# A change to a kernel

A Trainium2 kernel in Tile. Each change is traced through the code before it is run; then its result is given, and at the end why.

## The inputs

From the reference program:

~~~python
D_MODEL = 1024
BATCH = 1
SEQ = 512
DEPTH = 1
DEC_BATCH = 1
DEC_SEQ = 32
PAST_LEN = 256
CHUNK = 64
N_META = 16
D_FF = 2816
D_CONV = 1024
CONV_WIDTH = 3
N_HEADS = 16
QK_NOPE = 64
QK_ROPE = 32
QK_DIM = QK_NOPE + QK_ROPE
V_HEAD = 64
Q_LORA = 384
KV_LORA = 128
ROPE_THETA = 10000.0
RMS_EPS = 1e-6
Q_BLOCK = 128
NEG_INF = -1e30
COL_SIZES = (D_CONV, D_CONV, D_CONV, Q_LORA, KV_LORA, QK_ROPE, D_MODEL, D_MODEL)
D_IN_ALL = sum(COL_SIZES)
kernel_name = "hybrid_shortconv_mla_macaron_stream_step"
_drawn_inputs = setup_inputs
def setup_inputs(seed: int = 0) -> dict:
    key = jax.random.key(seed)
    ks = jax.random.split(key, 32)
    f32 = jnp.float32
    def nrm(k, shape, scale):
        return jax.random.normal(k, shape, f32) * scale
    def gain(k, dim):
        return 1.0 + 0.02 * jax.random.normal(k, (DEPTH, dim), f32)
    return {
        "x_prompt": nrm(ks[0], (BATCH, SEQ, D_MODEL), 1.0),
        "x_sample": nrm(ks[1], (DEC_BATCH, DEC_SEQ, D_MODEL), 1.0),
        "cache_conv": nrm(ks[2], (DEPTH, DEC_BATCH, CONV_WIDTH - 1, D_CONV), 1.0),
        "cache_kv_latent": nrm(ks[3], (DEPTH, DEC_BATCH, PAST_LEN, KV_LORA), 1.0),
        "cache_k_rope": nrm(ks[4], (DEPTH, DEC_BATCH, PAST_LEN, QK_ROPE), 1.0),
        "meta_tokens": nrm(ks[5], (N_META, D_MODEL), 1.0),
        "ffn1_norm": gain(ks[6], D_MODEL),
        "ffn1_w_gate": nrm(ks[7], (DEPTH, D_MODEL, D_FF), D_MODEL ** -0.5),
        "ffn1_w_up": nrm(ks[8], (DEPTH, D_MODEL, D_FF), D_MODEL ** -0.5),
        "ffn1_w_down": nrm(ks[9], (DEPTH, D_FF, D_MODEL), D_FF ** -0.5),
        "mix_norm": gain(ks[10], D_MODEL),
        "w_in_all": nrm(ks[11], (DEPTH, D_MODEL, D_IN_ALL), D_MODEL ** -0.5),
        "conv_w": nrm(ks[12], (DEPTH, CONV_WIDTH, D_CONV), CONV_WIDTH ** -0.5),
        "w_conv_out": nrm(ks[13], (DEPTH, D_CONV, D_MODEL), D_CONV ** -0.5),
        "q_a_norm": gain(ks[14], Q_LORA),
        "w_uq": nrm(ks[15], (DEPTH, Q_LORA, N_HEADS * QK_DIM), Q_LORA ** -0.5),
        "kv_a_norm": gain(ks[16], KV_LORA),
        "w_ukv": nrm(ks[17], (DEPTH, KV_LORA, N_HEADS * (QK_NOPE + V_HEAD)), KV_LORA ** -0.5),
        "q_norm": gain(ks[18], QK_DIM),
        "k_norm": gain(ks[19], QK_DIM),
        "w_mla_out": nrm(ks[20], (DEPTH, N_HEADS * V_HEAD, D_MODEL), (N_HEADS * V_HEAD) ** -0.5),
        "w_out_all": nrm(ks[21], (DEPTH, D_MODEL, D_MODEL), D_MODEL ** -0.5),
        "ffn2_norm": gain(ks[22], D_MODEL),
        "ffn2_w_gate": nrm(ks[23], (DEPTH, D_MODEL, D_FF), D_MODEL ** -0.5),
        "ffn2_w_up": nrm(ks[24], (DEPTH, D_MODEL, D_FF), D_MODEL ** -0.5),
        "ffn2_w_down": nrm(ks[25], (DEPTH, D_FF, D_MODEL), D_FF ** -0.5),
    }
def setup_inputs(seed=0):
    import zlib
    import numpy as np
    out = dict(_drawn_inputs(seed))
    spreads = {}
    factors = {'ffn1_norm': 4.803,
     'q_a_norm': 8.0,
     'kv_a_norm': 2.746,
     'q_norm': 8.0,
     'k_norm': 8.0,
     'ffn2_norm': 7.95,
     'cache_conv': 3.876}
    for name, (base, spread) in spreads.items():
        noise = np.random.default_rng([zlib.crc32(name.encode()), seed]).standard_normal(out[name].shape)
        drawn = base * np.exp(spread * noise) if base else spread * noise
        out[name] = __import__('jax').numpy.asarray(drawn.astype(out[name].dtype))
    for name, factor in factors.items():
        out[name] = (out[name] * factor).astype(out[name].dtype)
    return out
~~~

## The kernel

This version passes the check below.

~~~python
from contextlib import ExitStack
import numpy as np
import concourse.bacc as bacc
import concourse.bass as bass
import concourse.tile as tile
from concourse import mybir
from concourse._compat import with_exitstack
from concourse.bass_utils import run_bass_kernel_spmd
from concourse.masks import make_identity
F32 = mybir.dt.float32
F32R = mybir.dt.float32r
I32 = mybir.dt.int32
AF = mybir.ActivationFunctionType
ALU = mybir.AluOpType
AX = mybir.AxisListType
PSUM = bass.MemoryType.PSUM
DRAM = bass.MemoryType.DRAM
P = 128
D = 1024
KD = D // P
META, SAMP, SEQ, PAST = 16, 32, 512, 256
MS = META + SAMP
T = MS + SEQ
L = SAMP + SEQ
FF = 2816
NF = FF // P
HEADS, NOPE, ROPE, QK, VD = 16, 64, 32, 96, 64
HALF = ROPE // 2
QLORA, KVL = 384, 128
KQ = QLORA // P
EPS = 1e-6
CHUNK = 64
NQ = SEQ // P
G = 4
NG = HEADS // G
OB, OC, OV = 0, D, 2 * D
OQ = 3 * D
OKV = OQ + QLORA
OGC = OKV + KVL + ROPE
OGM = OGC + D
KEYS = PAST + SAMP + META + SEQ
KP = PAST + SAMP
QP = 96
QW = QP + SAMP + SEQ
NEG = -1e30
WMAX = 1152
@with_exitstack
def encoder_step(ctx: ExitStack, tc: tile.TileContext, i, o, dbg=None):
    nc = tc.nc
    V, S, PE, GP = nc.vector, nc.scalar, nc.tensor, nc.gpsimd
    def dma(out, in_):
        return nc.sync.dma_start(out, in_)
    def f(ap):
        return ap.bitcast(F32)
    gp = ctx.enter_context(tc.tile_pool(name="glob", bufs=1))
    wp = ctx.enter_context(tc.tile_pool(name="wts", bufs=3))
    dp = ctx.enter_context(tc.tile_pool(name="spill", bufs=1, space=DRAM))
    ident = gp.tile([P, P], F32, tag="ident", name="ident")
    make_identity(nc, ident)
    ones = gp.tile([P, 1], F32, tag="ones", name="ones")
    GP.memset(ones, 1.0)
    cT = gp.tile([P, 72], F32, tag="cT", name="cT")
    gkv = gp.tile([P, KVL], F32, tag="gkv", name="gkv")
    cs = gp.tile([P, 5, 2, HALF], F32, tag="cs", name="cs")
    xh = gp.tile([P, KD, T], F32R, tag="xh", name="xh")
    xl = gp.tile([P, KD, T], F32R, tag="xl", name="xl")
    r1 = gp.tile([P, 5], F32, tag="r1", name="r1")
    r2 = gp.tile([P, 5], F32, tag="r2", name="r2")
    r3 = gp.tile([P, 5], F32, tag="r3", name="r3")
    gqk = gp.tile([P, 2], F32, tag="gqk", name="gqk")
    y_dram = dp.tile([KD, P, T], F32, tag="y_dram", name="y_dram")
    cy_dram = dp.tile([KD, P, L], F32, tag="cy_dram", name="cy_dram")
    at_dram = dp.tile([KD, P, L], F32, tag="at_dram", name="at_dram")
    G1, GM, G2, GQA, CW, CC = 0, 8, 16, 24, 27, 51
    def split(hi, lo, src):
        S.copy(hi, src)
        V.tensor_sub(lo, src, f(hi))
    def wblock(srcs):
        raw = wp.tile([P, WMAX], F32, tag="wr", name="wr")
        hi = wp.tile([P, WMAX], F32R, tag="wh", name="wh")
        lo = wp.tile([P, WMAX], F32R, tag="wl", name="wl")
        pos = 0
        views = []
        for src in srcs:
            k, c = src.shape[0] // P, src.shape[1]
            dma(
                raw[:, pos : pos + k * c].rearrange("p (k c) -> p k c", c=c),
                src.rearrange("(k p) c -> p k c", p=P),
            )
            views.append(
                tuple(
                    t[:, pos : pos + k * c].rearrange("p (k c) -> p k c", c=c)
                    for t in (hi, lo)
                )
            )
            pos += k * c
        split(hi[:, :pos], lo[:, :pos], raw[:, :pos])
        return views
    def mm3(out, a, b, start, stop):
        PE.matmul(out, a[0], b[0], start=start, stop=False)
        PE.matmul(out, a[0], b[1], start=False, stop=False)
        PE.matmul(out, a[1], b[0], start=False, stop=stop)
    def rsqrt(pool, out, v, n, tag):
        sh = list(v.shape)
        a = pool.tile(sh, F32, tag=tag + "a", name=tag + "a")
        b = pool.tile(sh, F32, tag=tag + "b", name=tag + "b")
        V.tensor_scalar(
            out.bitcast(I32), v.bitcast(I32), -0.5, 1597463007.0, op0=ALU.mult, op1=ALU.add
        )
        for _ in range(3):
            V.tensor_mul(a, out, out)
            V.scalar_tensor_tensor(b, a, -0.5, v, op0=ALU.mult, op1=ALU.mult)
            V.scalar_tensor_tensor(out, b, 1.5, out, op0=ALU.add, op1=ALU.mult)
    def spread(psum, rstd, R, n_ms, meta_first):
        for t in range(5):
            ps = psum.tile([P, 512], F32, tag="acc", name="spread")
            n = P if t < 4 else n_ms
            PE.matmul(
                ps[:, :n],
                rstd[:n, t : t + 1].to_broadcast([n, P]),
                ident[:n, :n],
                start=True,
                stop=True,
            )
            if t < 4:
                V.tensor_copy(R[:, MS + t * P : MS + (t + 1) * P], ps[:, :P])
            elif meta_first:
                V.tensor_copy(R[:, :MS], ps[:, :MS])
            else:
                V.tensor_copy(R[:, META:MS], ps[:, :SAMP])
                if n_ms > SAMP:
                    V.tensor_copy(R[:, :META], ps[:, SAMP:MS])
    def halves(ap, lo=0):
        n = (T - lo) // 2
        return ap[:, lo:].rearrange("p (h n) -> p h n", n=n)
    def ffn(pool, psum, wg, wu, wd, lo, y, R, chunks, done):
        n = (T - lo) // 2
        Rv = halves(R, lo)
        cols = [slice(lo + j * n, lo + (j + 1) * n) for j in range(2)]
        f0 = 0
        for c, nf in enumerate(chunks):
            ah = pool.tile([P, max(chunks), T], F32R, tag="ah", name="ah")
            al = pool.tile([P, max(chunks), T], F32R, tag="al", name="al")
            for j in range(nf):
                fc = slice((f0 + j) * P, (f0 + j + 1) * P)
                acc = []
                for w in (wg, wu):
                    ((wh, wl),) = wblock([w[:, fc]])
                    ps = psum.tile([P, 2, 512], F32, tag="acc", name="gu")
                    for k in range(KD):
                        for q in range(2):
                            mm3(
                                ps[:, q, :n],
                                (wh[:, k], wl[:, k]),
                                (xh[:, k, cols[q]], xl[:, k, cols[q]]),
                                k == 0,
                                k == KD - 1,
                            )
                    acc.append(ps)
                tg = pool.tile([P, 2, n], F32, tag="tg", name="tg", bufs=2)
                V.tensor_mul(tg, acc[0][:, :, :n], Rv)
                sg = pool.tile([P, 2, n], F32, tag="sg", name="sg", bufs=2)
                S.activation(sg, tg, AF.Silu)
                tu = pool.tile([P, 2, n], F32, tag="tu", name="tu", bufs=2)
                V.tensor_mul(tu, acc[1][:, :, :n], Rv)
                V.tensor_mul(tu, tu, sg)
                S.copy(halves(ah[:, j], lo), tu)
                V.tensor_sub(halves(al[:, j], lo), tu, f(halves(ah[:, j], lo)))
            for m in range(KD):
                ((wh, wl),) = wblock([wd[f0 * P : (f0 + nf) * P, m * P : (m + 1) * P]])
                ps = psum.tile([P, 2, 512], F32, tag="acc", name="dn")
                for j in range(nf):
                    for q in range(2):
                        mm3(
                            ps[:, q, :n],
                            (wh[:, j], wl[:, j]),
                            (ah[:, j, cols[q]], al[:, j, cols[q]]),
                            j == 0,
                            j == nf - 1,
                        )
                V.scalar_tensor_tensor(
                    halves(y[:, m], lo), ps[:, :, :n], 0.5, halves(y[:, m], lo),
                    op0=ALU.mult, op1=ALU.add,
                )
                if c == len(chunks) - 1:
                    done(m)
            f0 += nf
    def gained(m, ysrc, gain, lo, sq, tmp):
        g = cT[:, gain + m : gain + m + 1]
        S.activation(xh[:, m, lo:], ysrc, AF.Identity, scale=g)
        V.scalar_tensor_tensor(
            xl[:, m, lo:], ysrc, g, f(xh[:, m, lo:]), op0=ALU.mult, op1=ALU.subtract
        )
        if m == 0:
            GP.tensor_mul(sq[:, lo:], ysrc, ysrc)
        else:
            GP.tensor_mul(tmp[:, lo:], ysrc, ysrc)
            GP.tensor_add(sq[:, lo:], sq[:, lo:], tmp[:, lo:])
    def norm_stats(pool, psum, sq, rstd, meta):
        ps = psum.tile([P, 2, 512], F32, tag="acc", name="stat")[:, 0]
        ms = pool.tile([P, 5], F32, tag="ms", name="ms")
        V.memset(ms, 1.0)
        for t in range(4):
            PE.matmul(
                ps[:, t : t + 1], sq[:, MS + t * P : MS + (t + 1) * P], ones,
                start=True, stop=True,
            )
        if meta:
            sqm = pool.tile([P, MS], F32, tag="sqm", name="sqm")
            GP.tensor_copy(sqm[:, :SAMP], sq[:, META:MS])
            GP.tensor_copy(sqm[:, SAMP:], sq[:, :META])
            PE.matmul(ps[:MS, 4:5], sqm, ones, start=True, stop=True)
        else:
            PE.matmul(ps[:SAMP, 4:5], sq[:, META:MS], ones, start=True, stop=True)
        V.tensor_scalar(ms[:, :4], ps[:, :4], 1.0 / D, EPS, op0=ALU.mult, op1=ALU.add)
        n = MS if meta else SAMP
        V.tensor_scalar(ms[:n, 4:5], ps[:n, 4:5], 1.0 / D, EPS, op0=ALU.mult, op1=ALU.add)
        rsqrt(pool, rstd, ms, 5, "nr")
    def spread2(psum, rstd, R, n=MS):
        for t in range(5):
            if t % 2 == 0:
                ps = psum.tile([P, 2, 512], F32, tag="acc", name="spread")
            m = P if t < 4 else n
            PE.matmul(
                ps[:, t % 2, :m], rstd[:m, t : t + 1].to_broadcast([m, P]), ident[:m, :m],
                start=True, stop=True,
            )
            if t < 4:
                V.tensor_copy(R[:, MS + t * P : MS + (t + 1) * P], ps[:, t % 2, :P])
            else:
                V.tensor_copy(R[:, META:MS], ps[:, t % 2, :SAMP])
                if n > SAMP:
                    V.tensor_copy(R[:, :META], ps[:, t % 2, SAMP:MS])
    kvt = gp.tile([P, 5, KVL + ROPE], F32, tag="kvt", name="kvt")
    R1 = gp.tile([P, T], F32, tag="R", name="R1", bufs=2)
    with ExitStack() as es:
        pool = es.enter_context(tc.tile_pool(name="ffn1", bufs=1))
        y = pool.tile([P, KD, T], F32, tag="y", name="y")
        R2 = gp.tile([P, T], F32, tag="R", name="R2", bufs=2)
        yms = pool.tile([P, KD, MS], F32, tag="yms", name="yms")
        sq = pool.tile([P, T], F32, tag="sq", name="sq")
        tmp = pool.tile([P, T], F32, tag="sqt", name="sqt")
        with tc.tile_pool(name="ps0", bufs=8, space=PSUM) as psum:
            xp = pool.tile([P, 4, D], F32, tag="ah", name="xp")
            xm = pool.tile([P, D], F32, tag="al", name="xm")
            craw = pool.tile([P, P], F32, tag="craw", name="craw")
            for s, n, r in (
                (i["ffn1_norm"], 8, G1), (i["mix_norm"], 8, GM), (i["ffn2_norm"], 8, G2),
                (i["q_a_norm"], 3, GQA),
            ):
                dma(craw[r : r + n], s.rearrange("o (k p) -> (o k) p", p=P))
            dma(craw[CW : CW + 24], i["conv_w"].rearrange("o j (k p) -> (o j k) p", p=P))
            dma(craw[CC : CC + 16], i["cache_conv"].rearrange("o b j (k p) -> (o b j k) p", p=P))
            dma(xm[:META], i["meta_tokens"])
            dma(xm[META:MS], i["x_sample"][0])
            for t in range(4):
                dma(xp[:, t], i["x_prompt"][0, t * P : (t + 1) * P])
            qkr = pool.tile([2, QK], F32, tag="qkr", name="qkr")
            dma(qkr[0:1], i["q_norm"])
            dma(qkr[1:2], i["k_norm"])
            dma(gkv, i["kv_a_norm"].to_broadcast([P, KVL]))
            dma(cs, i["c_rope"])
            ps = psum.tile([P, 512], F32, tag="acc", name="pc")
            PE.transpose(ps[:, : CC + 16], craw[: CC + 16], ident[: CC + 16, : CC + 16])
            V.tensor_copy(cT[:, : CC + 16], ps[:, : CC + 16])
            ps = psum.tile([P, 512], F32, tag="acc", name="pc")
            PE.transpose(ps[:QK, :2], qkr, ident[:2, :2])
            V.tensor_copy(gqk[:QK], ps[:QK, :2])
            ss = pool.tile([P, 5], F32, tag="ss", name="ss")
            V.memset(ss, 1.0)
            for q in range(2):
                c0, c1 = ((0, 304), (304, 560))[q]
                for k in range(KD):
                    ps = psum.tile([P, 512], F32, tag="acc", name="px")
                    kc = slice(k * P, (k + 1) * P)
                    if q == 0:
                        PE.transpose(ps[:, :MS], xm[:MS, kc], ident[:MS, :MS])
                    for j in range(2):
                        t = 2 * q + j
                        off = MS + t * P - c0
                        PE.transpose(ps[:, off : off + P], xp[:, t, kc], ident)
                    src = ps[:, : c1 - c0]
                    g = cT[:, G1 + k : G1 + k + 1]
                    S.activation(xh[:, k, c0:c1], src, AF.Identity, scale=g)
                    V.scalar_tensor_tensor(
                        xl[:, k, c0:c1], src, g, f(xh[:, k, c0:c1]),
                        op0=ALU.mult, op1=ALU.subtract,
                    )
                    V.tensor_copy(y[:, k, c0:c1], src)
            for t in range(5):
                junk = pool.tile([P, D], F32, tag="junk", name="junk")
                src = xp[:, t] if t < 4 else xm[:MS]
                n = P if t < 4 else MS
                S.activation(junk[:n], src, AF.Square, accum_out=ss[:n, t : t + 1])
            ms = pool.tile([P, 5], F32, tag="ms", name="ms")
            V.tensor_scalar(ms, ss, 1.0 / D, EPS, op0=ALU.mult, op1=ALU.add)
            rsqrt(pool, r1, ms, 5, "nr")
            spread(psum, r1, R1, MS, True)
        with tc.tile_pool(name="ps1", bufs=4, space=PSUM) as psum:
            def done(m):
                dma(y_dram[m], y[:, m])
                V.tensor_copy(yms[:, m, :SAMP], y[:, m, META:MS])
                V.tensor_copy(yms[:, m, SAMP:], y[:, m, :META])
                gained(m, y[:, m], GM, 0, sq, tmp)
            ffn(
                pool, psum, i["ffn1_w_gate"][0], i["ffn1_w_up"][0], i["ffn1_w_down"][0],
                0, y, R1, (8, 8, 6), done,
            )
            norm_stats(pool, psum, sq, r2, True)
            wkv = pool.tile([P, KD, KVL + ROPE], F32, tag="wkv", name="wkv")
            dma(wkv, i["w_in_all"][0, :, OKV:OGC].rearrange("(k p) c -> p k c", p=P))
            for k in range(KD):
                V.tensor_scalar_mul(wkv[:, k], wkv[:, k], cT[:, GM + k : GM + k + 1])
            V.memset(kvt[:, 4], 0.0)
            for t in range(5):
                if t % 2 == 0:
                    ps = psum.tile([P, 2, 512], F32, tag="acc", name="kv")
                n = P if t < 4 else MS
                out = ps[:n, t % 2, : KVL + ROPE]
                for k in range(KD):
                    lhs = y[:, k, MS + t * P : MS + (t + 1) * P] if t < 4 else yms[:, k]
                    PE.matmul(out, lhs, wkv[:, k], start=k == 0, stop=k == KD - 1)
                S.copy(kvt[:n, t], out)
            spread2(psum, r2, R2)
    with ExitStack() as es:
        pool = es.enter_context(tc.tile_pool(name="mix", bufs=1))
        psum = es.enter_context(tc.tile_pool(name="ps2", bufs=3, space=PSUM))
        def acc():
            return psum.tile([P, 512], F32, tag="acc", name="acc")
        def tps():
            return psum.tile([P, 512], F32, tag="t", name="t")
        RR = pool.tile([P, T], F32, tag="RR", name="RR")
        GP.tensor_mul(RR, R2, R2)
        sqw = pool.tile([P, 7 * G * NOPE], F32, tag="sqw", name="sqw", bufs=1)
        kpe = pool.tile([P, 7, ROPE], F32, tag="kpe", name="kpe")
        pc = pool.tile([P, 2, KVL], F32, tag="pc", name="pc")
        dma(pc, i["cache_kv_latent"][0, 0].rearrange("(t p) c -> p t c", p=P))
        dma(kpe[:, 5:7], i["cache_k_rope"][0, 0].rearrange("(t p) c -> p t c", p=P))
        V.tensor_mul(kvt, kvt, r2[:, :, None].to_broadcast([P, 5, KVL + ROPE]))
        kv = kvt[:, :, :KVL]
        sqk = sqw[:, : 5 * KVL].rearrange("p (t c) -> p t c", c=KVL)
        V.tensor_mul(sqk, kv, kv)
        sk = pool.tile([P, 5], F32, tag="sk", name="sk")
        rk5 = pool.tile([P, 5], F32, tag="rk5", name="rk5")
        V.reduce_sum(sk, sqk, axis=AX.X)
        V.tensor_scalar(sk, sk, 1.0 / KVL, EPS, op0=ALU.mult, op1=ALU.add)
        rsqrt(pool, rk5, sk, 5, "kr")
        V.tensor_mul(kv, kv, rk5[:, :, None].to_broadcast([P, 5, KVL]))
        V.tensor_mul(kv, kv, gkv[:, None, :].to_broadcast([P, 5, KVL]))
        dma(o[3][0, 0, META:].rearrange("(t p) c -> p t c", p=P), kvt[:, :4, :KVL])
        dma(o[3][0, 0, :META], kvt[SAMP:MS, 4, :KVL])
        dma(o[6][0, 0], kvt[:SAMP, 4, :KVL])
        def rope(x1, x2, cos, sin, y1, y2, shape):
            n = int(np.prod(shape[1:]))
            tmp = []
            for j, (a, b) in enumerate(((x1, cos), (x2, sin), (x2, cos), (x1, sin))):
                t = pool.tile([P, 5 * G * HALF], F32, tag=f"rt{j}", name="rt")
                t = t[:, :n]
                if len(shape) == 4:
                    t = t.rearrange("p (a b c) -> p a b c", b=shape[2], c=shape[3])
                else:
                    t = t.rearrange("p (a c) -> p a c", c=shape[2])
                GP.tensor_mul(t, a, b)
                tmp.append(t)
            GP.tensor_sub(y1, tmp[0], tmp[1])
            GP.tensor_add(y2, tmp[2], tmp[3])
        rope(
            kvt[:, :, KVL : KVL + HALF], kvt[:, :, KVL + HALF :], cs[:, :, 0], cs[:, :, 1],
            kpe[:, :5, :HALF], kpe[:, :5, HALF:], [P, 5, HALF],
        )
        dma(o[4][0, 0, META:].rearrange("(t p) c -> p t c", p=P), kpe[:, :4])
        dma(o[4][0, 0, :META], kpe[SAMP:MS, 4])
        dma(o[7][0, 0], kpe[:SAMP, 4])
        ssr = pool.tile([P, 7], F32, tag="ssr", name="ssr")
        sqr = pool.tile([P, 7, ROPE], F32, tag="sqr", name="sqr")
        V.tensor_mul(sqr, kpe, kpe)
        V.reduce_sum(ssr, sqr, axis=AX.X)
        kvh = pool.tile([P, 7 * P], F32R, tag="kvh", name="kvh")
        kvl = pool.tile([P, 7 * P], F32R, tag="kvl", name="kvl")
        V.memset(f(kvh[:, 512:640]), 0.0)
        V.memset(f(kvl[:, 512:640]), 0.0)
        ps = tps()
        for t in range(4):
            PE.transpose(ps[:, t * P : (t + 1) * P], kvt[:, t, :KVL], ident)
        split(kvh[:, :512], kvl[:, :512], ps)
        ps = tps()
        PE.transpose(ps[:, :MS], kvt[:MS, 4, :KVL], ident[:MS, :MS])
        for t in range(2):
            PE.transpose(ps[:, P + t * P : P + (t + 1) * P], pc[:, t], ident)
        split(kvh[:, 512 : 512 + MS], kvl[:, 512 : 512 + MS], ps[:, :MS])
        split(kvh[:, 640:896], kvl[:, 640:896], ps[:, P : 3 * P])
        qh = pool.tile([P, KQ, L], F32R, tag="qh", name="qh")
        ql = pool.tile([P, KQ, L], F32R, tag="ql", name="ql")
        sqq = pool.tile([P, L], F32, tag="sqq", name="sqq")
        NL = L // 2
        for m in range(KQ):
            ((wh, wl),) = wblock([i["w_in_all"][0, :, OQ + m * P : OQ + (m + 1) * P]])
            g = cT[:, GQA + m : GQA + m + 1]
            for q in range(2):
                ps = acc()[:, :NL]
                c = slice(q * NL, (q + 1) * NL)
                x = slice(META + q * NL, META + (q + 1) * NL)
                for k in range(KD):
                    mm3(ps, (wh[:, k], wl[:, k]), (xh[:, k, x], xl[:, k, x]), k == 0, k == KD - 1)
                S.activation(qh[:, m, c], ps, AF.Identity, scale=g)
                V.scalar_tensor_tensor(
                    ql[:, m, c], ps, g, f(qh[:, m, c]), op0=ALU.mult, op1=ALU.subtract
                )
                if m == 0:
                    S.activation(sqq[:, c], ps, AF.Square)
                else:
                    S.activation(sqw[:, c], ps, AF.Square)
                    GP.tensor_add(sqq[:, c], sqq[:, c], sqw[:, c])
        ps = tps()
        for t in range(4):
            PE.matmul(
                ps[:, t : t + 1], sqq[:, SAMP + t * P : SAMP + (t + 1) * P], ones,
                start=True, stop=True,
            )
        PE.matmul(ps[:SAMP, 4:5], sqq[:, :SAMP], ones, start=True, stop=True)
        mq = pool.tile([P, 5], F32, tag="mq", name="mq")
        rq = pool.tile([P, 5], F32, tag="rq", name="rq")
        rq2 = pool.tile([P, 5], F32, tag="rq2", name="rq2")
        V.memset(mq, 1.0)
        V.scalar_tensor_tensor(
            mq[:, :4], ps[:, :4], 1.0 / QLORA, r2[:, :4], op0=ALU.mult, op1=ALU.mult
        )
        V.scalar_tensor_tensor(
            mq[:SAMP, 4:5], ps[:SAMP, 4:5], 1.0 / QLORA, r2[:SAMP, 4:5],
            op0=ALU.mult, op1=ALU.mult,
        )
        V.tensor_mul(mq, mq, r2)
        V.tensor_scalar_add(mq, mq, EPS)
        rsqrt(pool, rq, mq, 5, "kr")
        V.tensor_mul(rq, rq, r2)
        V.tensor_mul(rq2, rq, rq)
        gs = pool.tile([P, 1], F32, tag="gs", name="gs")
        V.scalar_tensor_tensor(
            gs[:QK], gqk[:QK, 0:1], QK ** -0.5, gqk[:QK, 1:2], op0=ALU.mult, op1=ALU.mult
        )
        KR = QK + 4
        kTh = pool.tile([P, KEYS], F32R, tag="kTh", name="kTh")
        kTl = pool.tile([P, KEYS], F32R, tag="kTl", name="kTl")
        qTh = pool.tile([P, QW], F32R, tag="qTh", name="qTh")
        qTl = pool.tile([P, QW], F32R, tag="qTl", name="qTl")
        cm = sqw[QK:KR, : KEYS + QW]
        dma(cm, i["c_mask"])
        S.copy(kTh[QK:KR], cm[:, :KEYS])
        S.copy(qTh[QK:KR], cm[:, KEYS:])
        V.memset(f(kTl[QK:KR]), 0.0)
        V.memset(f(qTl[QK:KR]), 0.0)
        V.memset(f(qTh[:QK, :QP]), 0.0)
        V.memset(f(qTl[:QK, :QP]), 0.0)
        NV = [META + (t + 1) * P for t in range(NQ)]
        PO = [sum(NV[:t]) + 32 * t for t in range(NQ)]
        pw = pool.tile([P, sum(NV) + 32 * NQ], F32, tag="pw", name="pw")
        for t in range(NQ):
            GP.memset(pw[:, PO[t] : PO[t] + 32], 0.0)
        NT = [512, 384, 256, 256]
        pTh = [pool.tile([P, n], F32R, tag=f"pTh{j}", name="pTh") for j, n in enumerate(NT)]
        pTl = [pool.tile([P, n], F32R, tag=f"pTl{j}", name="pTl") for j, n in enumerate(NT)]
        V.memset(f(pTh[3][:, :P]), 0.0)
        V.memset(f(pTl[3][:, :P]), 0.0)
        pMh = pool.tile([P, 512], F32R, tag="pMh", name="pMh")
        pMl = pool.tile([P, 512], F32R, tag="pMl", name="pMl")
        def expand(g):
            ((u0h, u0l),) = wblock([i["w_uq"][0, : 2 * P, g * G * QK : (g + 1) * G * QK]])
            (u1h, u1l), (kwh, kwl) = wblock(
                [
                    i["w_uq"][0, 2 * P :, g * G * QK : (g + 1) * G * QK],
                    i["w_ukv"][0, :, g * G * P : (g + 1) * G * P],
                ]
            )
            K = pool.tile([P, 7, G, QK], F32, tag="K", name="K")
            Vh = pool.tile([P, 7, G, VD], F32R, tag="Vh", name="Vh")
            Vl = pool.tile([P, 7, G, VD], F32R, tag="Vl", name="Vl")
            for t in range(7):
                ps = acc()
                c = slice(t * P, (t + 1) * P)
                mm3(ps, (kvh[:, c], kvl[:, c]), (kwh[:, 0], kwl[:, 0]), True, True)
                ps = ps.rearrange("p (h c) -> p h c", c=P)
                S.copy(K[:, t, :, :NOPE], ps[:, :, :NOPE])
                split(Vh[:, t], Vl[:, t], ps[:, :, NOPE:])
            sq = sqw.rearrange("p (t h c) -> p t h c", h=G, c=NOPE)
            GP.tensor_mul(sq, K[:, :, :, :NOPE], K[:, :, :, :NOPE])
            vk = pool.tile([P, 7, G], F32, tag="vk", name="vk")
            rk = pool.tile([P, 7, G], F32, tag="rk", name="rk")
            V.reduce_sum(vk, sq, axis=AX.X)
            V.tensor_add(vk, vk, ssr[:, :, None].to_broadcast([P, 7, G]))
            V.tensor_scalar(vk, vk, 1.0 / QK, EPS, op0=ALU.mult, op1=ALU.add)
            rsqrt(pool, rk, vk, 7 * G, "ka")
            V.tensor_mul(
                K[:, :, :, :NOPE], K[:, :, :, :NOPE],
                rk[:, :, :, None].to_broadcast([P, 7, G, NOPE]),
            )
            V.tensor_mul(
                K[:, :, :, NOPE:], kpe[:, :, None, :].to_broadcast([P, 7, G, ROPE]),
                rk[:, :, :, None].to_broadcast([P, 7, G, ROPE]),
            )
            Q = pool.tile([P, 5, G, QK], F32, tag="Q", name="Q")
            for t in range(5):
                ps = acc()[:, : G * QK]
                c = slice(SAMP + t * P, SAMP + (t + 1) * P) if t < 4 else slice(0, P)
                for k in range(KQ):
                    w = (u0h[:, k], u0l[:, k]) if k < 2 else (u1h[:, 0], u1l[:, 0])
                    mm3(ps, (qh[:, k, c], ql[:, k, c]), w, k == 0, k == KQ - 1)
                S.copy(Q[:, t], ps.rearrange("p (h c) -> p h c", c=QK))
            sqv = pool.tile([P, 5 * G * QK], F32, tag="sqv", name="sqv")
            sq = sqv.rearrange("p (t h c) -> p t h c", h=G, c=QK)
            GP.tensor_mul(sqv, Q.rearrange("p t h c -> p (t h c)"), Q.rearrange("p t h c -> p (t h c)"))
            vq = pool.tile([P, 5, G], F32, tag="vq", name="vq")
            rr = pool.tile([P, 5, G], F32, tag="rr", name="rr")
            V.reduce_sum(vq, sq, axis=AX.X)
            V.scalar_tensor_tensor(
                vq, vq, 1.0 / QK, rq2[:, :, None].to_broadcast([P, 5, G]),
                op0=ALU.mult, op1=ALU.mult,
            )
            V.tensor_scalar_add(vq, vq, EPS)
            rsqrt(pool, rr, vq, 5 * G, "qa")
            V.tensor_mul(rr, rr, rq[:, :, None].to_broadcast([P, 5, G]))
            V.tensor_mul(Q, Q, rr[:, :, :, None].to_broadcast([P, 5, G, QK]))
            rope(
                Q[:, :, :, NOPE : NOPE + HALF], Q[:, :, :, NOPE + HALF :],
                cs[:, :, 0, None, :].to_broadcast([P, 5, G, HALF]),
                cs[:, :, 1, None, :].to_broadcast([P, 5, G, HALF]),
                Q[:, :, :, NOPE : NOPE + HALF], Q[:, :, :, NOPE + HALF :], [P, 5, G, HALF],
            )
            return K, Vh, Vl, Q
        def head(h, K, Vh, Vl, Q, at, pS):
            pk = acc()
            for t in range(4):
                PE.transpose(pk[:QK, t * P : (t + 1) * P], K[:, t, h], ident)
            ck = slice(KP + META, KEYS)
            S.activation(kTh[:QK, ck], pk[:QK], AF.Identity, scale=gs[:QK])
            V.scalar_tensor_tensor(
                kTl[:QK, ck], pk[:QK], gs[:QK], f(kTh[:QK, ck]), op0=ALU.mult, op1=ALU.subtract
            )
            pk = acc()
            for t in range(2):
                PE.transpose(pk[:QK, t * P : (t + 1) * P], K[:, 5 + t, h], ident)
            PE.transpose(pk[:QK, PAST : PAST + MS], K[:MS, 4, h], ident[:MS, :MS])
            e = PAST + MS
            PE.transpose(pk[:QK, e : e + SAMP], Q[:SAMP, 4, h], ident[:SAMP, :SAMP])
            S.activation(kTh[:QK, :e], pk[:QK, :e], AF.Identity, scale=gs[:QK])
            V.scalar_tensor_tensor(
                kTl[:QK, :e], pk[:QK, :e], gs[:QK], f(kTh[:QK, :e]),
                op0=ALU.mult, op1=ALU.subtract,
            )
            cq = slice(QP, QP + SAMP)
            split(qTh[:QK, cq], qTl[:QK, cq], pk[:QK, e : e + SAMP])
            pk = acc()
            for t in range(4):
                PE.transpose(pk[:QK, t * P : (t + 1) * P], Q[:, t, h], ident)
            cq = slice(QP + SAMP, QW)
            split(qTh[:QK, cq], qTl[:QK, cq], pk[:QK])
            nm = pool.tile([P, 5], F32, tag="nm", name="nm", bufs=2)
            sm = pool.tile([P, 5], F32, tag="sm", name="sm", bufs=2)
            inv = pool.tile([P, 5], F32, tag="inv", name="inv", bufs=2)
            def score(out, q0, k0, n):
                mm3(
                    out,
                    (qTh[:KR, q0 : q0 + P], qTl[:KR, q0 : q0 + P]),
                    (kTh[:KR, k0 : k0 + n], kTl[:KR, k0 : k0 + n]),
                    True,
                    True,
                )
            def soft(col, src, dst, rows=slice(0, P)):
                V.tensor_reduce(
                    nm[rows, col : col + 1], src, axis=AX.XY if len(src.shape) == 3 else AX.X,
                    op=ALU.max, negate=True,
                )
                S.activation(
                    dst, src, AF.Exp, bias=nm[rows, col : col + 1], accum_out=sm[rows, col : col + 1]
                )
            ps = psum.tile([P, 2, 512], F32, tag="s", name="s", bufs=1)
            q0 = QP + SAMP
            score(ps[:, 0, :192], q0, KP, 192)
            score(ps[:, 0, 192 : 192 + NV[1]], q0 + P, KP, NV[1])
            score(ps[:, 1, : NV[2]], q0 + 2 * P, KP, NV[2])
            def pv(t):
                return pw[:, PO[t] + 32 : PO[t] + 32 + NV[t]]
            soft(0, ps[:, 0, : NV[0]], pv(0))
            soft(1, ps[:, 0, 192 : 192 + NV[1]], pv(1))
            soft(2, ps[:, 1, : NV[2]], pv(2))
            ps = psum.tile([P, 2, 512], F32, tag="s", name="s", bufs=1)
            n = NV[3] // 2
            for j in range(2):
                score(ps[:, j, :n], q0 + 3 * P, KP + j * n, n)
            soft(3, ps[:, :, :n], pv(3).rearrange("p (j n) -> p j n", n=n))
            V.reciprocal(inv[:, :4], sm[:, :4])
            for t in range(NQ):
                V.tensor_scalar_mul(pv(t), pv(t), inv[:, t : t + 1])
            rows = slice(SAMP * h, SAMP * (h + 1))
            ps = tps()
            score(ps[:, :KP], QP - SAMP * h, 0, KP)
            soft(4, ps[rows, :KP], pS[rows], rows)
            V.reciprocal(inv[rows, 4:5], sm[rows, 4:5])
            V.tensor_scalar_mul(pS[rows], pS[rows], inv[rows, 4:5])
            ps = tps()
            for t in range(NQ):
                PE.transpose(ps[:MS, t * P : (t + 1) * P], pw[:, PO[t] : PO[t] + MS], ident)
            split(pMh[:MS], pMl[:MS], ps[:MS])
            for j in range(NQ):
                ps = tps()
                for t in range(j, NQ):
                    a = PO[t] + MS + j * P
                    PE.transpose(ps[:, (t - j) * P : (t - j + 1) * P], pw[:, a : a + P], ident)
                n = (NQ - j) * P
                z = NT[j] - n
                split(pTh[j][:, z:], pTl[j][:, z:], ps[:, :n])
            ov = tps()
            c = slice((h // 2) * 2, (h // 2) * 2 + 2)
            def vv(t, rows=slice(0, P)):
                return tuple(
                    v[rows, t, c].rearrange("p h c -> p (h c)") for v in (Vh, Vl)
                )
            mr = slice(SAMP, MS)
            for j in range(NQ):
                mm3(ov[:, 512 - NT[j] :], vv(j), (pTh[j], pTl[j]), j == 0, False)
            mm3(ov, vv(4, mr), (pMh[mr], pMl[mr]), False, True)
            half = slice((h % 2) * VD, (h % 2 + 1) * VD)
            V.tensor_copy(at[half, h // 2, SAMP:], ov[half])
        def sample_values(Vh, Vl, at, pS):
            ps = tps()
            for j in range(2):
                PE.transpose(ps[:, j * P : (j + 1) * P], pS[:, j * P : (j + 1) * P], ident)
            PE.transpose(ps[:SAMP, 2 * P : 3 * P], pS[:, 2 * P :], ident)
            sh = pool.tile([P, 3, P], F32R, tag="sTh", name="sTh")
            sl = pool.tile([P, 3, P], F32R, tag="sTl", name="sTl")
            split(sh[:, :2], sl[:, :2], ps[:, : 2 * P].rearrange("p (j c) -> p j c", c=P))
            split(sh[:SAMP, 2], sl[:SAMP, 2], ps[:SAMP, 2 * P : 3 * P])
            ov = tps()
            for j, (t, n) in enumerate(((5, P), (6, P), (4, SAMP))):
                mm3(
                    ov[:, : G * VD],
                    (sh[:n, j], sl[:n, j]),
                    tuple(v[:n, t].rearrange("p h c -> p (h c)") for v in (Vh, Vl)),
                    j == 0,
                    j == 2,
                )
            so = pool.tile([P, G * VD], F32, tag="so", name="so")
            S.copy(so, ov[:, : G * VD])
            ps = tps()
            for j in range(2):
                PE.transpose(ps[:, j * P : (j + 1) * P], so[:, j * P : (j + 1) * P], ident)
            for h in range(G):
                half = slice((h % 2) * VD, (h % 2 + 1) * VD)
                a = (h // 2) * P + h * SAMP
                V.tensor_copy(at[half, h // 2, :SAMP], ps[half, a : a + SAMP])
        for g in range(NG):
            K, Vh, Vl, Q = expand(g)
            at = pool.tile([P, G // 2, L], F32, tag="at", name="at")
            pS = pool.tile([P, KP], F32, tag="pS", name="pS")
            for h in range(G):
                head(h, K, Vh, Vl, Q, at, pS)
            sample_values(Vh, Vl, at, pS)
            for j in range(G // 2):
                dma(at_dram[g * (G // 2) + j], at[:, j])
        ncv = pool.tile([P, 4, KD], F32, tag="ncv", name="ncv")
        NC = (T - META + 4) // 2
        C0 = META - 4
        EX = SEQ + 2 + SAMP + 2
        for c in range(KD):
            def project(off, lo, n):
                ((wh, wl),) = wblock([i["w_in_all"][0, :, off + c * P : off + (c + 1) * P]])
                for q in range(2):
                    ps = acc()[:, :n]
                    x = slice(lo + q * n, lo + (q + 1) * n)
                    for k in range(KD):
                        mm3(ps, (wh[:, k], wl[:, k]), (xh[:, k, x], xl[:, k, x]), k == 0, k == KD - 1)
                    yield q, ps, x
            c1 = pool.tile([P, 2 * NC], F32, tag="c1", name="c1")
            for q, ps, x in project(OC, C0, NC):
                V.tensor_mul(c1[:, q * NC : (q + 1) * NC], ps, RR[:, x])
            ext = pool.tile([P, EX], F32, tag="ext", name="ext")
            GP.tensor_copy(
                ext[:, SEQ + 2 : SEQ + 4],
                cT[:, CC : CC + 16].rearrange("p (j k) -> p j k", k=KD)[:, :, c],
            )
            for q, ps, x in project(OV, C0, NC):
                b = q * NC
                if q == 0:
                    V.tensor_mul(ext[:, :2], ps[:, 2:4], c1[:, 2:4])
                    V.tensor_mul(ext[:, SEQ + 4 :], ps[:, 4 : 4 + SAMP], c1[:, 4 : 4 + SAMP])
                    V.tensor_mul(
                        ext[:, 2 : 2 + NC - 36], ps[:, 36:], c1[:, 36:NC]
                    )
                else:
                    V.tensor_mul(ext[:, 2 + NC - 36 : 2 + SEQ], ps, c1[:, NC:])
            GP.tensor_copy(ncv[:, 0:2, c], ext[:, SEQ : SEQ + 2])
            GP.tensor_copy(ncv[:, 2:4, c], ext[:, EX - 2 : EX])
            cv = pool.tile([P, EX - 2], F32, tag="cv", name="cv")
            taps = [cT[:, CW + 8 * j + c : CW + 8 * j + c + 1] for j in range(3)]
            S.activation(cv, ext[:, : EX - 2], AF.Identity, scale=taps[0])
            for j in (1, 2):
                V.scalar_tensor_tensor(
                    cv, ext[:, j : j + EX - 2], taps[j], cv, op0=ALU.mult, op1=ALU.add
                )
            b1 = pool.tile([P, L], F32, tag="b1", name="b1")
            for q, ps, x in project(OB, META, NL):
                V.tensor_mul(b1[:, q * NL : (q + 1) * NL], ps, R2[:, x])
            GP.tensor_mul(b1[:, :SAMP], b1[:, :SAMP], cv[:, SEQ + 2 :])
            GP.tensor_mul(b1[:, SAMP:], b1[:, SAMP:], cv[:, :SEQ])
            dma(cy_dram[c], b1)
        ps = tps()
        PE.transpose(ps[: 4 * KD, :P], ncv.rearrange("p j c -> p (j c)"), ident)
        nco = pool.tile([4 * KD, P], F32, tag="nco", name="nco")
        V.tensor_copy(nco, ps[: 4 * KD, :P])
        for j in range(2):
            dma(o[2][0, 0, j].rearrange("(c p) -> c p", p=P), nco[j * KD : (j + 1) * KD])
            dma(o[5][0, 0, j].rearrange("(c p) -> c p", p=P), nco[(2 + j) * KD : (3 + j) * KD])
    with ExitStack() as es:
        yp = es.enter_context(tc.tile_pool(name="y2", bufs=1))
        y = yp.tile([P, KD, T], F32, tag="y", name="y")
        R3 = gp.tile([P, T], F32, tag="R", name="R3", bufs=2)
        NL = L // 2
        with ExitStack() as es2:
            pool = es2.enter_context(tc.tile_pool(name="late", bufs=1))
            psum = es2.enter_context(tc.tile_pool(name="ps3", bufs=4, space=PSUM))
            sq = pool.tile([P, T], F32, tag="sq", name="sq")
            tmp = pool.tile([P, T], F32, tag="sqt", name="sqt")
            def reload(src):
                hi = pool.tile([P, KD, L], F32R, tag="vh", name="vh")
                lo = pool.tile([P, KD, L], F32R, tag="vl", name="vl")
                for k in range(KD):
                    raw = pool.tile([P, L], F32, tag="raw", name="raw", bufs=3)
                    dma(raw, src[k])
                    split(hi[:, k], lo[:, k], raw)
                return hi, lo
            def project(w, ops, off):
                ((wh, wl),) = wblock([w])
                ps = psum.tile([P, 2, 512], F32, tag="acc", name="late")
                for k in range(KD):
                    for q in range(2):
                        x = slice(off + q * NL, off + (q + 1) * NL)
                        mm3(
                            ps[:, q, :NL], (wh[:, k], wl[:, k]),
                            (ops[0][:, k, x], ops[1][:, k, x]), k == 0, k == KD - 1,
                        )
                return ps[:, :, :NL]
            def gate(off, m):
                ps = project(i["w_in_all"][0, :, off + m * P : off + (m + 1) * P], (xh, xl), META)
                sg = pool.tile([P, 2, NL], F32, tag="sg", name="sg", bufs=3)
                V.tensor_mul(sg, ps, halves(R2, META))
                S.activation(sg, sg, AF.Sigmoid)
                return sg
            cb = pool.tile([P, KD, L], F32, tag="cb", name="cb")
            ops = reload(cy_dram)
            for m in range(KD):
                sg = gate(OGC, m)
                ps = project(i["w_conv_out"][0, :, m * P : (m + 1) * P], ops, 0)
                V.tensor_mul(cb[:, m].rearrange("p (h n) -> p h n", n=NL), ps, sg)
            ops = reload(at_dram)
            mh = pool.tile([P, KD, L], F32R, tag="mh", name="mh")
            ml = pool.tile([P, KD, L], F32R, tag="ml", name="ml")
            for m in range(KD):
                sg = gate(OGM, m)
                ps = project(i["w_mla_out"][0, :, m * P : (m + 1) * P], ops, 0)
                V.tensor_mul(sg, ps, sg)
                sgf = sg.rearrange("p h n -> p (h n)")
                GP.tensor_add(sgf, sgf, cb[:, m])
                split(mh[:, m], ml[:, m], sgf)
            for m in range(KD):
                ps = project(i["w_out_all"][0, :, m * P : (m + 1) * P], (mh, ml), 0)
                yo = pool.tile([P, L], F32, tag="yo", name="yo", bufs=2)
                dma(yo, y_dram[m, :, META:])
                V.tensor_add(
                    halves(y[:, m], META), ps, yo.rearrange("p (h n) -> p h n", n=NL)
                )
                gained(m, y[:, m, META:], G2, META, sq, tmp)
            norm_stats(pool, psum, sq, r3, False)
            spread2(psum, r3, R3, SAMP)
        with ExitStack() as es2:
            pool = es2.enter_context(tc.tile_pool(name="ffn2", bufs=1))
            psum = es2.enter_context(tc.tile_pool(name="ps4", bufs=4, space=PSUM))
            def done(m):
                ps = psum.tile([P, 2, 512], F32, tag="acc", name="yt")
                for t in range(4):
                    PE.transpose(
                        ps[:, 0, t * P : (t + 1) * P], y[:, m, MS + t * P : MS + (t + 1) * P], ident
                    )
                PE.transpose(ps[:SAMP, 1, :P], y[:, m, META:MS], ident)
                ot = pool.tile([P, 4, P], F32, tag="ot", name="ot", bufs=2)
                os = pool.tile([SAMP, P], F32, tag="os", name="os", bufs=2)
                S.copy(ot, ps[:, 0].rearrange("p (t c) -> p t c", c=P))
                V.tensor_copy(os, ps[:SAMP, 1, :P])
                mc = slice(m * P, (m + 1) * P)
                dma(o[0][0, :, mc].rearrange("(t p) c -> p t c", p=P), ot)
                dma(o[1][0, :, mc], os)
            ffn(
                pool, psum, i["ffn2_w_gate"][0], i["ffn2_w_up"][0], i["ffn2_w_down"][0],
                META, y, R3, (8, 8, 6), done,
            )
_OUTS = [
    (1, SEQ, D), (1, SAMP, D), (1, 1, 2, D), (1, 1, META + SEQ, KVL), (1, 1, META + SEQ, ROPE),
    (1, 1, 2, D), (1, 1, SAMP, KVL), (1, 1, SAMP, ROPE),
]
def constants():
    inv = (10000.0 ** (-np.arange(HALF, dtype=np.float64) / HALF)).astype(np.float32)
    pos = np.zeros((P, 5), np.float32)
    for t in range(4):
        pos[:, t] = META + t * P + np.arange(P)
    pos[:SAMP, 4] = META + PAST + np.arange(SAMP)
    pos[SAMP:MS, 4] = np.arange(META)
    ang = (pos[:, :, None] * inv).astype(np.float64)
    c_rope = np.stack([np.cos(ang), np.sin(ang)], axis=2).astype(np.float32)
    mask = np.zeros((4, KEYS + QW), np.float32)
    for t in range(NQ):
        k0 = KP + META + t * P + CHUNK
        mask[t, k0 : k0 + CHUNK] = NEG
        q0 = KEYS + QP + SAMP + t * P
        mask[t, q0 : q0 + CHUNK] = 1.0
    return {"c_rope": c_rope, "c_mask": mask}
def build(inputs, debug=False):
    nc = bacc.Bacc("TRN2", target_bir_lowering=False, num_devices=1, dynamic_dma_scratch_size=1024)
    arrays, ins = {}, {}
    for name, a in list(inputs.items()) + list(constants().items()):
        a = np.ascontiguousarray(a)
        arrays[f"in_{name}_dram"] = a
        ap = nc.dram_tensor(
            f"in_{name}_dram", a.shape, mybir.dt.from_np(a.dtype), kind="ExternalInput"
        ).ap()
        ins[name] = ap
    outs = [
        nc.dram_tensor(f"out_{n}_dram", s, F32, kind="ExternalOutput").ap()
        for n, s in enumerate(_OUTS)
    ]
    dbg = None
    if debug:
        dbg = nc.dram_tensor("dbg", (KD, P, T), F32, kind="ExternalOutput").ap()
    with tile.TileContext(nc) as tc:
        encoder_step(tc, ins, outs, dbg)
    return nc, arrays
def kernel(**inputs):
    nc, arrays = build(inputs)
    r = run_bass_kernel_spmd(nc, [arrays], core_ids=[0])
    return tuple(r.results[0][f"out_{n}_dram"] for n in range(len(_OUTS)))
~~~

## The check

Each version is built for the chip and then run in the instruction-level simulator with its race detector on. The run must end, and the outputs must be finite and agree with the reference within bounds. A version can fail by a data race, a semaphore race, a deadlock, NaN or inf, wrong values, a read of memory that it has not written, or a refusal by the build. The simulator fills memory that was never written with NaN and refuses most reads of bytes that still belong to an earlier tile. Tile gives a tile its slot at its first write; tiles of one tag take their slots in the order in which the code first writes them, while other ready work may be reordered; a deadlock over slots is found when the kernel is built.

## Change 1, to the kernel above

~~~diff
--- before.py
+++ after.py
@@ -43,7 +43,8 @@
 QP = 96
 QW = QP + SAMP + SEQ
 NEG = -1e30
-WMAX = 1152
+WMAX = KD * P
+WE = G * (KQ * QK + P)
 @with_exitstack
 def encoder_step(ctx: ExitStack, tc: tile.TileContext, i, o, dbg=None):
     nc = tc.nc
@@ -75,10 +76,10 @@
     def split(hi, lo, src):
         S.copy(hi, src)
         V.tensor_sub(lo, src, f(hi))
-    def wblock(srcs):
-        raw = wp.tile([P, WMAX], F32, tag="wr", name="wr")
-        hi = wp.tile([P, WMAX], F32R, tag="wh", name="wh")
-        lo = wp.tile([P, WMAX], F32R, tag="wl", name="wl")
+    def wblock(srcs, tiles=None):
+        raw, hi, lo = tiles or (
+            wp.tile([P, WMAX], d, tag=t, name=t) for d, t in ((F32, "wr"), (F32R, "wh"), (F32R, "wl"))
+        )
         pos = 0
         views = []
         for src in srcs:
@@ -326,12 +327,14 @@
         pool = es.enter_context(tc.tile_pool(name="mix", bufs=1))
         psum = es.enter_context(tc.tile_pool(name="ps2", bufs=3, space=PSUM))
         def acc():
-            return psum.tile([P, 512], F32, tag="acc", name="acc")
+            return psum.tile([P, 512], F32, tag="acc", name="acc", bufs=2)
+        def facc():
+            return psum.tile([P, 512], F32, tag="f", name="f", bufs=2)
         def tps():
-            return psum.tile([P, 512], F32, tag="t", name="t")
+            return psum.tile([P, 512], F32, tag="t", name="t", bufs=2)
         RR = pool.tile([P, T], F32, tag="RR", name="RR")
         GP.tensor_mul(RR, R2, R2)
-        sqw = pool.tile([P, 7 * G * NOPE], F32, tag="sqw", name="sqw", bufs=1)
+        sqw = pool.tile([P, 5 * G * QK], F32, tag="sqw", name="sqw")
         kpe = pool.tile([P, 7, ROPE], F32, tag="kpe", name="kpe")
         pc = pool.tile([P, 2, KVL], F32, tag="pc", name="pc")
         dma(pc, i["cache_kv_latent"][0, 0].rearrange("(t p) c -> p t c", p=P))
@@ -464,12 +467,14 @@
         pMh = pool.tile([P, 512], F32R, tag="pMh", name="pMh")
         pMl = pool.tile([P, 512], F32R, tag="pMl", name="pMl")
         def expand(g):
-            ((u0h, u0l),) = wblock([i["w_uq"][0, : 2 * P, g * G * QK : (g + 1) * G * QK]])
-            (u1h, u1l), (kwh, kwl) = wblock(
-                [
-                    i["w_uq"][0, 2 * P :, g * G * QK : (g + 1) * G * QK],
-                    i["w_ukv"][0, :, g * G * P : (g + 1) * G * P],
-                ]
+            wu = i["w_uq"][0, :, g * G * QK : (g + 1) * G * QK]
+            (uh, ul), (kwh, kwl) = wblock(
+                [wu, i["w_ukv"][0, :, g * G * P : (g + 1) * G * P]],
+                (
+                    sqw,
+                    pool.tile([P, WE], F32R, tag="weh", name="weh"),
+                    pool.tile([P, WE], F32R, tag="wel", name="wel"),
+                ),
             )
             K = pool.tile([P, 7, G, QK], F32, tag="K", name="K")
             Vh = pool.tile([P, 7, G, VD], F32R, tag="Vh", name="Vh")
@@ -481,7 +486,7 @@
                 ps = ps.rearrange("p (h c) -> p h c", c=P)
                 S.copy(K[:, t, :, :NOPE], ps[:, :, :NOPE])
                 split(Vh[:, t], Vl[:, t], ps[:, :, NOPE:])
-            sq = sqw.rearrange("p (t h c) -> p t h c", h=G, c=NOPE)
+            sq = sqw[:, : 7 * G * NOPE].rearrange("p (t h c) -> p t h c", h=G, c=NOPE)
             GP.tensor_mul(sq, K[:, :, :, :NOPE], K[:, :, :, :NOPE])
             vk = pool.tile([P, 7, G], F32, tag="vk", name="vk")
             rk = pool.tile([P, 7, G], F32, tag="rk", name="rk")
@@ -502,12 +507,13 @@
                 ps = acc()[:, : G * QK]
                 c = slice(SAMP + t * P, SAMP + (t + 1) * P) if t < 4 else slice(0, P)
                 for k in range(KQ):
-                    w = (u0h[:, k], u0l[:, k]) if k < 2 else (u1h[:, 0], u1l[:, 0])
-                    mm3(ps, (qh[:, k, c], ql[:, k, c]), w, k == 0, k == KQ - 1)
+                    mm3(
+                        ps, (qh[:, k, c], ql[:, k, c]), (uh[:, k], ul[:, k]), k == 0, k == KQ - 1
+                    )
                 S.copy(Q[:, t], ps.rearrange("p (h c) -> p h c", c=QK))
-            sqv = pool.tile([P, 5 * G * QK], F32, tag="sqv", name="sqv")
-            sq = sqv.rearrange("p (t h c) -> p t h c", h=G, c=QK)
-            GP.tensor_mul(sqv, Q.rearrange("p t h c -> p (t h c)"), Q.rearrange("p t h c -> p (t h c)"))
+            sq = sqw.rearrange("p (t h c) -> p t h c", h=G, c=QK)
+            Qf = Q.rearrange("p t h c -> p (t h c)")
+            GP.tensor_mul(sqw, Qf, Qf)
             vq = pool.tile([P, 5, G], F32, tag="vq", name="vq")
             rr = pool.tile([P, 5, G], F32, tag="rr", name="rr")
             V.reduce_sum(vq, sq, axis=AX.X)
@@ -664,7 +670,7 @@
             def project(off, lo, n):
                 ((wh, wl),) = wblock([i["w_in_all"][0, :, off + c * P : off + (c + 1) * P]])
                 for q in range(2):
-                    ps = acc()[:, :n]
+                    ps = facc()[:, :n]
                     x = slice(lo + q * n, lo + (q + 1) * n)
                     for k in range(KD):
                         mm3(ps, (wh[:, k], wl[:, k]), (xh[:, k, x], xl[:, k, x]), k == 0, k == KD - 1)
~~~

### Trace

**Step 1. The hunks, in order.**
- Constants: `WMAX` goes from 1152 to `KD * P` = 1024. `WE = G * (KQ * QK + P)` = 4·(288+128) = 1664.
- `wblock`: optional `tiles`. The default takes "wr", "wh" and "wl" from a generator.
- PSUM in the mix phase: "acc" and "t" get `bufs=2`, and a new tag "f" gets `bufs=2`.
- `sqw`: width 1792 becomes 1920, still one slot.
- `expand` weights: one block of `w_uq` and `w_ukv`, raw in `sqw`, hi and lo in new tags "weh" and "wel".
- K squares: the view becomes `sqw[:, : 7 * G * NOPE]`.
- Q matmuls use `uh[:, k]`. Q squares go to `sqw`, and the tag "sqv" disappears.
- Conv `project` takes `facc()`.

**Step 2. Does every default `wblock` caller fit 1024 columns?** FFN gate and up blocks are [1024, 128], so k·c = 8·128 = 1024. Down blocks are `nf`·128: 1024, 1024, then 768 for chunks (8, 8, 6). The Q-latent, conv, gate, `w_conv_out`, `w_mla_out` and `w_out_all` blocks are 1024. The only 1152-wide user was the old `w_uq`/`w_ukv` block, and it now passes its own tiles. All names in `WE` are defined above it.

**Step 3. The generator.** `tiles or (...)` yields three tiles in the order F32, F32R, F32R, and these unpack to `raw, hi, lo`. A tuple passed in is truthy. The dtypes match the old code.

**Step 4. The `expand` layout.** `wu` has shape [384, 384], so k = 3, c = 384 and columns 0–1151 are used. `w_ukv` gives [128, 512], k = 1, columns 1152–1663. `pos` ends at 1664, equal to `WE` and below 1920. `split(hi[:, :pos], lo[:, :pos], raw[:, :pos])` writes all of weh and wel. The K/V matmul reads `kwh[:, 0]`, 512 columns, one full bank of fp32. The Q matmul reads `uh[:, k]`, k = 0, 1, 2, at columns 0, 384 and 768. Rows k·128+p match `qh[:, k]`, whose block m = k came from latent columns m·128+p. Previously k = 2 came from `u1h[:, 0]`, the rows from 256 on, which are the same rows. The values are unchanged.

**Step 5. Can `sqw` as staging be overwritten while it is needed?** Before the groups, `cm = sqw[QK:KR, : KEYS + QW]` covers 816+640 = 1456 columns. It is read by `S.copy(kTh[QK:KR], ...)` and `S.copy(qTh[QK:KR], ...)`. The weight DMAs of `expand(0)` overlap those bytes in the same tile, so the tile's access history makes them wait for both copies. Inside one trip the order is:
- DMA columns 0–1663.
- S copy and V subtract read them.
- `GP.tensor_mul(sq, ...)` writes 0–1791.
- `V.reduce_sum(vk, sq, ...)` reads them.
- `GP.tensor_mul(sqw, Qf, Qf)` writes 0–1919.
- `V.reduce_sum(vq, sq, ...)` reads them.

The DMAs of g = 1 follow that last reduce, and the same holds up to g = 3. Each pair overlaps on one named tile, so Tile generates the waits. The matmuls read weh and wel, not `sqw`, so the square may replace the raw weights. Every read range was written first: 1664 by two DMAs, 1792 by 7·4·64, 1920 by 5·4·96. The Python name `sq` is rebound only after the `vk` reduce has used it.

**Step 6. Can weh and wel, one slot each, lock up?** Their first writers for g = 1 are the S copy and the V subtract. They need the last readers of g = 0, the Q matmuls at t = 4. Those need only `qh`, `ql` and an "acc" slot, whose earlier tiles are drained by S and V work of `expand(0)`. None of that depends on g = 1. The raw DMA of g = 1 likewise waits only on work of g = 0. No cycle forms.

**Step 7. PSUM banks.** acc 2 + f 2 + t 2 + s, [P, 2, 512] with one buffer, 2 banks = 8 banks. Before it was 3+3+2 = 8. This fits exactly, and ps1 and ps3 are in separate scopes.

**Step 8. Do two "t" slots suffice?** In `head` the order is the sample score, the meta transposes, four `pTh` transposes, then `ov`. Each before `ov` is drained by its `soft` or `split` before anything later needs it. `ov` takes the slot of the j = 2 transpose tile, whose readers write pTh[2] and pTl[2]. Those wait on this head's own transposes and on the previous head's matmuls. While `ov` is open no further "t" tile has to get a slot to finish it. In `sample_values`, `ps`, `ov` and the second `ps` are used in sequence; the third reads `so`, already copied from `ov`, and takes the slot of the split tile. Setup tiles follow the same pattern.

**Step 9. Two "acc" and two "f" slots.** `expand` drains each `acc()` in its own trip, and `head` drains three `pk` tiles one after another. For OC, OV and OB, `project` yields a tile which the loop body reads with V before the next allocation. At most two are open, and no accumulation needs a second. Since `facc` is a separate tag, conv work may be scheduled earlier beside attention. Besides its "f" tiles and the `w_in_all` input, it touches `xh`, `xl`, `RR`, `R2`, `cT`, wr/wh/wl, `c1`, `ext`, `cv`, `b1`, `ncv` and `cy_dram`, none of which the attention groups write. Two live PSUM tiles never share a bank.

**Step 10. SBUF space.** Change: weh and wel 2·6656 = +13312, sqw +512, sqv −7680, nine weight buffers −9·512 = −4608. The net is +1536 bytes per partition. Sum with 32-byte padding:
- glob: 45632. wts: 9·4096 = 36864.
- mix, up to `pc`: RR 2240, sqw 7680, kpe 896, pc 1024 = 11840.
- kr and rope scratch, sqr, ssr, kvh/kvl: 128+5120+928+7168 = 13344.
- qh/ql, sqq, small: 13056+2176+128 = 15360.
- kT, qT, pw, pT, pM: 6528+5120+5888+11264+4096 = 32896.
- weh/wel, K, V pair, Q: 13312+10752+14336+7680 = 46080.
- statistics 512+384+192 = 1088; sTh/sTl, so, at, pS 9600; conv 128+4416+2208+2176+512 = 9440.

The mix total is 139648, and the whole is 222144. The Trainium skill's SBUF page gives 224 KiB = 229376 active. The kernel sets `dynamic_dma_scratch_size=1024`, leaving 228352 and about 6.1 KiB spare. Other phases only lose the 4608 bytes of wts.

**Step 11. Operand rules.** `GP.tensor_mul(sqw, Qf, Qf)` stays in SBUF, as GpSimd requires, with F32 on all sides. The DMAs into `sqw` are F32 to F32, partitions on dim 0, with no cast on the sync queue. The rounding to F32R is still done by S and V writes. Each matmul output is 384 or 512 fp32, within one bank.

**Step 12. Weighing.** The riskiest new access is the weight DMA of group g+1 into `sqw` against `V.reduce_sum(vq, sq, axis=AX.X)` of group g. It is closed by `sqw` being one tracked tile passed in the `tiles` tuple. The next risks are the slot cut to two and the SBUF growth, and both counts close. No fault was found, so the forecast is that the version passes.

Verdict before the run: it passes the check (chance of passing: 93 in 100).

### Result

The version passed the check.

## Why change 1 passed

A near version deadlocked:

~~~text
DeadlockException: Deadlock detected!
Tile wr_5265 (needed by I-5268, InstDMACopy from kernel.py::52) is waiting for a slot of tag 'wr' (without tag= or offset=, a tile's tag is its name) of pool 'mix' (bufs=1); all of that tag's slots are held by wr_4626.
Tile wh_4627 (needed by I-4631, InstTensorCopy from kernel.py::76) is waiting for a slot of tag 'wh' (without tag= or offset=, a tile's tag is its name) of pool 'mix' (bufs=1); all of that tag's slots are held by wh_4621.
[cut]
~~~

From that version to this one (the hunks that bear on the fault; 3 others are left out):

~~~diff
--- before.py
+++ after.py
@@ -76,9 +77,8 @@
         S.copy(hi, src)
         V.tensor_sub(lo, src, f(hi))
-    def wblock(srcs, pool=None, n=WMAX, bufs=3):
-        pool = pool or wp
-        raw = pool.tile([P, n], F32, tag="wr", name="wr", bufs=bufs)
-        hi = pool.tile([P, n], F32R, tag="wh", name="wh", bufs=bufs)
-        lo = pool.tile([P, n], F32R, tag="wl", name="wl", bufs=bufs)
+    def wblock(srcs, tiles=None):
+        raw, hi, lo = tiles or (
+            wp.tile([P, WMAX], d, tag=t, name=t) for d, t in ((F32, "wr"), (F32R, "wh"), (F32R, "wl"))
+        )
         pos = 0
         views = []
@@ -468,13 +468,12 @@
         pMl = pool.tile([P, 512], F32R, tag="pMl", name="pMl")
         def expand(g):
-            ((u0h, u0l),) = wblock(
-                [i["w_uq"][0, : 2 * P, g * G * QK : (g + 1) * G * QK]], pool, 896, 1
-            )
-            (u1h, u1l), (kwh, kwl) = wblock(
-                [
-                    i["w_uq"][0, 2 * P :, g * G * QK : (g + 1) * G * QK],
-                    i["w_ukv"][0, :, g * G * P : (g + 1) * G * P],
-                ],
-                pool, 896, 1,
+            wu = i["w_uq"][0, :, g * G * QK : (g + 1) * G * QK]
+            (uh, ul), (kwh, kwl) = wblock(
+                [wu, i["w_ukv"][0, :, g * G * P : (g + 1) * G * P]],
+                (
+                    sqw,
+                    pool.tile([P, WE], F32R, tag="weh", name="weh"),
+                    pool.tile([P, WE], F32R, tag="wel", name="wel"),
+                ),
             )
             K = pool.tile([P, 7, G, QK], F32, tag="K", name="K")
@@ -509,10 +508,11 @@
                 c = slice(SAMP + t * P, SAMP + (t + 1) * P) if t < 4 else slice(0, P)
                 for k in range(KQ):
-                    w = (u0h[:, k], u0l[:, k]) if k < 2 else (u1h[:, 0], u1l[:, 0])
-                    mm3(ps, (qh[:, k, c], ql[:, k, c]), w, k == 0, k == KQ - 1)
+                    mm3(
+                        ps, (qh[:, k, c], ql[:, k, c]), (uh[:, k], ul[:, k]), k == 0, k == KQ - 1
+                    )
                 S.copy(Q[:, t], ps.rearrange("p (h c) -> p h c", c=QK))
-            sqv = pool.tile([P, 5 * G * QK], F32, tag="sqv", name="sqv")
-            sq = sqv.rearrange("p (t h c) -> p t h c", h=G, c=QK)
-            GP.tensor_mul(sqv, Q.rearrange("p t h c -> p (t h c)"), Q.rearrange("p t h c -> p (t h c)"))
+            sq = sqw.rearrange("p (t h c) -> p t h c", h=G, c=QK)
+            Qf = Q.rearrange("p t h c -> p (t h c)")
+            GP.tensor_mul(sqw, Qf, Qf)
             vq = pool.tile([P, 5, G], F32, tag="vq", name="vq")
             rr = pool.tile([P, 5, G], F32, tag="rr", name="rr")
~~~

The riskiest point is the pair "weh" and "wel", which have one slot each in a `bufs=1` pool. It holds because `expand` allocates them once per group. `wblock([wu, i["w_ukv"][...]], (sqw, ...))` puts all three `w_uq` blocks and `w_ukv` in one hi and one lo tile. For these slots group g+1 then waits for matmuls of group g, none of which needs the new tile. `sqw` is one tracked tile, so its reuse is ordered by waits.

The near version called `wblock(..., pool, 896, 1)` twice per group. The first call's "wh" holds `u0h`, which the Q matmuls read up to t = 4. The second call's "wh" holds `u1h` and `kwh`. The K/V matmuls need `kwh`, and their "acc" tiles come before those of the Q sums in the code, so they must be written first; every Q sum also needs `u1h` at k = 2. So `u0h` cannot be released before the second tile is written, and that tile has no slot. The message says this: `wh_4627`, needed by I-4631, waits on the slot held by `wh_4621`. `wr_5265` waiting on `wr_4626` is likely the next group's raw load queued behind it.

The rule, from the code and the message: a tile that cannot be released before a later same-tag tile is written cannot share one slot with it. The kernel before the change had the two calls too, protected by `bufs=3` in `wts`.

On a chip. No chip run of this version is shown, and a pass in the simulator leaves that open.

The trace in hindsight. The forecast was right. Step 6, with the single block counted in step 4, decided it: the new slots wait only on the previous group's work. Step 2 is false in "The only 1152-wide user was the old `w_uq`/`w_ukv` block": the old calls used 2·384 = 768 and 384 + 512 = 896 columns, and no caller passed 1024. Step 11 is false in "Each matmul output is 384 or 512 fp32": the conv outputs through `facc()` are 274 or 272 wide. Neither changes the finding. The byte sums in step 10 recount to 139648, 222144 and a net of +1536. The pass settles the doubts about SBUF space, two-slot PSUM tags and staging in `sqw`, as far as the build and simulator check them.

To carry over. When weight tiles move to a one-slot tag, count how many tiles of that tag one trip keeps live at once: if an early one must still be read after a later one is first needed, give them a second slot, another tag or a single merged tile.
